# A change to a kernel

A Trainium2 kernel in raw Bass for eight cores. Each change is traced through the code before it is run; then its result is given, and at the end why.

## The reference

~~~python
import jax, jax.numpy as jnp
from jax import lax
import numpy as np
D_MODEL = 1024
BATCH = 8
SEQ = 2048
DEPTH = 1
DEC_BATCH = 16
DEC_SEQ = 64
PAST_LEN = 1024
CHUNK = 64
N_HEADS = 16
HEAD_DIM = 64
ATTN_DIM = N_HEADS * HEAD_DIM
CONV_DIM = 1024
CONV_WIDTH = 3
D_FF = 2816
Q_BLOCK = 128
N_MOD = 9
EPS = 1e-6
OFF_Q = 0
OFF_K = OFF_Q + ATTN_DIM
OFF_V = OFF_K + ATTN_DIM
OFF_F = OFF_V + ATTN_DIM
OFF_B = OFF_F + N_HEADS
OFF_C = OFF_B + CONV_DIM
OFF_X = OFF_C + CONV_DIM
OFF_GA = OFF_X + CONV_DIM
OFF_GC = OFF_GA + ATTN_DIM
IN_COLS = OFF_GC + CONV_DIM
MIX_DIM = ATTN_DIM
kernel_name = "fox_shortconv_macaron_adaln_stream"
def rmsnorm(x, g):
    xf = x.astype(jnp.float32)
    y = xf * lax.rsqrt(jnp.mean(xf * xf, axis=-1, keepdims=True) + EPS)
    return (y * g.astype(jnp.float32)).astype(x.dtype)
def modulate(h, shift, scale):
    return h * (1 + scale[:, None, :]) + shift[:, None, :]
def swiglu(h, w_in, w_out):
    a, b = jnp.split(h @ w_in, 2, axis=-1)
    return (jax.nn.silu(a) * b) @ w_out
def fox_attention(q, k, v, logf, past_k, past_v, past_logf):
    B, H, T, _ = q.shape
    P = past_k.shape[2]
    k_all = jnp.concatenate([past_k.astype(k.dtype), k], axis=2)
    v_all = jnp.concatenate([past_v.astype(v.dtype), v], axis=2)
    F = jnp.cumsum(jnp.concatenate([past_logf.astype(jnp.float32), logf], axis=-1), axis=-1)
    k_pos = jnp.arange(P + T)
    q_pos = P + jnp.arange(T)
    Fq = F[..., P:]
    scale = HEAD_DIM ** -0.5
    def attend(args):
        qb, Fqb, qpb = args
        s = jnp.einsum('bhqd,bhkd->bhqk', qb, k_all, preferred_element_type=jnp.float32) * scale
        s = s + (Fqb[..., :, None] - F[..., None, :])
        s = jnp.where(k_pos[None, :] <= qpb[:, None], s, -jnp.inf)
        p = jax.nn.softmax(s, axis=-1)
        return jnp.einsum('bhqk,bhkd->bhqd', p.astype(v_all.dtype), v_all)
    if T <= Q_BLOCK:
        return attend((q, Fq, q_pos))
    nb = T // Q_BLOCK
    qb = q.reshape(B, H, nb, Q_BLOCK, HEAD_DIM).transpose(2, 0, 1, 3, 4)
    Fqb = Fq.reshape(B, H, nb, Q_BLOCK).transpose(2, 0, 1, 3)
    qpb = q_pos.reshape(nb, Q_BLOCK)
    o = lax.map(attend, (qb, Fqb, qpb))
    return o.transpose(1, 2, 0, 3, 4).reshape(B, H, T, HEAD_DIM)
def short_conv(u, past_u, w):
    T = u.shape[1]
    up = jnp.concatenate([past_u.astype(u.dtype), u], axis=1)
    y = w[0] * up[:, 0:T]
    for j in range(1, CONV_WIDTH):
        y = y + w[j] * up[:, j:j + T]
    return y, up[:, -(CONV_WIDTH - 1):]
def encoder_layer(x, c, past_k, past_v, past_logf, past_u,
                  w_ada, b_ada, g_ffn1, w_ffn1_in, w_ffn1_out, g_mix, w_in, b_f,
                  conv_w, w_out, g_ffn2, w_ffn2_in, w_ffn2_out):
    B, T, _ = x.shape
    mod = jax.nn.silu(c) @ w_ada + b_ada
    sh1, sc1, gt1, sh2, sc2, gt2, sh3, sc3, gt3 = jnp.split(mod, N_MOD, axis=-1)
    h = modulate(rmsnorm(x, g_ffn1), sh1, sc1)
    x = x + 0.5 * gt1[:, None, :] * swiglu(h, w_ffn1_in, w_ffn1_out)
    h = modulate(rmsnorm(x, g_mix), sh2, sc2)
    z = h @ w_in
    def heads(a):
        return a.reshape(B, T, N_HEADS, HEAD_DIM).transpose(0, 2, 1, 3)
    q = heads(z[..., OFF_Q:OFF_K])
    k = heads(z[..., OFF_K:OFF_V])
    v = heads(z[..., OFF_V:OFF_F])
    logf = jax.nn.log_sigmoid((z[..., OFF_F:OFF_B] + b_f).astype(jnp.float32)).transpose(0, 2, 1)
    o_attn = fox_attention(q, k, v, logf, past_k, past_v, past_logf)
    o_attn = o_attn.transpose(0, 2, 1, 3).reshape(B, T, ATTN_DIM)
    u = z[..., OFF_C:OFF_X] * z[..., OFF_X:OFF_GA]
    conv_y, new_u = short_conv(u, past_u, conv_w)
    o_conv = z[..., OFF_B:OFF_C] * conv_y
    m = (jax.nn.sigmoid(z[..., OFF_GA:OFF_GC]) * o_attn
         + jax.nn.sigmoid(z[..., OFF_GC:IN_COLS]) * o_conv)
    x = x + gt2[:, None, :] * (m @ w_out)
    h = modulate(rmsnorm(x, g_ffn2), sh3, sc3)
    x = x + 0.5 * gt3[:, None, :] * swiglu(h, w_ffn2_in, w_ffn2_out)
    return x, k, v, logf, new_u
def setup_inputs(seed: int = 0) -> dict:
    key = jax.random.key(seed)
    ks = jax.random.split(key, 24)
    f32 = jnp.float32
    nrm = lambda k, s, sc: jax.random.normal(k, s, f32) * sc
    gain = lambda k, s: 1.0 + 0.05 * jax.random.normal(k, s, f32)
    return {
        "x_prompt": nrm(ks[0], (BATCH, SEQ, D_MODEL), 1.0),
        "x_sample": nrm(ks[1], (DEC_BATCH, DEC_SEQ, D_MODEL), 1.0),
        "cache_k": nrm(ks[2], (DEPTH, DEC_BATCH, N_HEADS, PAST_LEN, HEAD_DIM), 1.0),
        "cache_v": nrm(ks[3], (DEPTH, DEC_BATCH, N_HEADS, PAST_LEN, HEAD_DIM), 1.0),
        "cache_logf": jax.nn.log_sigmoid(2.5 + jax.random.normal(ks[4], (DEPTH, DEC_BATCH, N_HEADS, PAST_LEN), f32)),
        "state_conv": nrm(ks[5], (DEPTH, DEC_BATCH, CONV_WIDTH - 1, CONV_DIM), 1.0),
        "c_prompt": nrm(ks[6], (BATCH, D_MODEL), 1.0),
        "c_sample": nrm(ks[7], (DEC_BATCH, D_MODEL), 1.0),
        "w_ada": nrm(ks[8], (DEPTH, D_MODEL, N_MOD * D_MODEL), D_MODEL ** -0.5),
        "b_ada": nrm(ks[9], (DEPTH, N_MOD * D_MODEL), 0.02),
        "g_ffn1": gain(ks[10], (DEPTH, D_MODEL)),
        "w_ffn1_in": nrm(ks[11], (DEPTH, D_MODEL, 2 * D_FF), D_MODEL ** -0.5),
        "w_ffn1_out": nrm(ks[12], (DEPTH, D_FF, D_MODEL), D_FF ** -0.5),
        "g_mix": gain(ks[13], (DEPTH, D_MODEL)),
        "w_in": nrm(ks[14], (DEPTH, D_MODEL, IN_COLS), D_MODEL ** -0.5),
        "b_f": jax.random.uniform(ks[15], (DEPTH, N_HEADS), f32, 1.0, 4.0),
        "conv_w": nrm(ks[16], (DEPTH, CONV_WIDTH, CONV_DIM), CONV_WIDTH ** -0.5),
        "w_out": nrm(ks[17], (DEPTH, MIX_DIM, D_MODEL), MIX_DIM ** -0.5),
        "g_ffn2": gain(ks[18], (DEPTH, D_MODEL)),
        "w_ffn2_in": nrm(ks[19], (DEPTH, D_MODEL, 2 * D_FF), D_MODEL ** -0.5),
        "w_ffn2_out": nrm(ks[20], (DEPTH, D_FF, D_MODEL), D_FF ** -0.5),
        "g_final": gain(ks[21], (D_MODEL,)),
    }
def reference(x_prompt, x_sample, cache_k, cache_v, cache_logf, state_conv, c_prompt, c_sample,
              w_ada, b_ada, g_ffn1, w_ffn1_in, w_ffn1_out, g_mix, w_in, b_f, conv_w, w_out,
              g_ffn2, w_ffn2_in, w_ffn2_out, g_final):
    Bp = x_prompt.shape[0]
    empty_kv = jnp.zeros((Bp, N_HEADS, 0, HEAD_DIM), x_prompt.dtype)
    empty_f = jnp.zeros((Bp, N_HEADS, 0), jnp.float32)
    zero_u = jnp.zeros((Bp, CONV_WIDTH - 1, CONV_DIM), x_prompt.dtype)
    xp, xs = x_prompt, x_sample
    kp, vp, fp, up, ksm, vsm, fsm, usm = [], [], [], [], [], [], [], []
    for l in range(DEPTH):
        w = (w_ada[l], b_ada[l], g_ffn1[l], w_ffn1_in[l], w_ffn1_out[l], g_mix[l], w_in[l], b_f[l],
             conv_w[l], w_out[l], g_ffn2[l], w_ffn2_in[l], w_ffn2_out[l])
        xp, k_, v_, f_, u_ = encoder_layer(xp, c_prompt, empty_kv, empty_kv, empty_f, zero_u, *w)
        kp.append(k_); vp.append(v_); fp.append(f_); up.append(u_)
        xs, k_, v_, f_, u_ = encoder_layer(xs, c_sample, cache_k[l], cache_v[l], cache_logf[l],
                                           state_conv[l], *w)
        ksm.append(k_); vsm.append(v_); fsm.append(f_); usm.append(u_)
    y_prompt = rmsnorm(xp, g_final)
    y_sample = rmsnorm(xs, g_final)
    return (y_prompt, y_sample,
            jnp.stack(kp), jnp.stack(vp), jnp.stack(fp), jnp.stack(up),
            jnp.stack(ksm), jnp.stack(vsm), jnp.stack(fsm), jnp.stack(usm))
~~~

## The kernel

This version passes the check below. Parts that the changes do not touch are left out, as marked.

~~~python
import struct
import numpy as np
import concourse.bass as bass
import concourse.mybir as mybir
from concourse.bass_utils import run_bass_kernel_spmd
from contextlib import ExitStack
F32 = mybir.dt.float32
BF16 = mybir.dt.bfloat16
AF = mybir.ActivationFunctionType
ALU = mybir.AluOpType
NCORES = 8
D = 1024
NT = 2176
NPR = 2048
# ... lines 15 to 29 left out
MASKVAL = -30000.0
# ... lines 31 to 52 left out
class Prog:
# ... lines 54 to 69 left out
    def _collect(self, eng_sem, reads, writes, waits, is_pe):
        need = {}
        def add(tok):
# ... lines 73 to 79 left out
        for b in reads:
            add(b.w)
        for b in writes:
            add(b.w)
            for s, v in b.r.items():
                add((s, v))
        for t in waits:
            add(t)
        return need
    def _update(self, tok, reads, writes):
        s, v = tok
        for b in reads:
# ... lines 92 to 96 left out
    def _push(self, eng, fn, need, sem, tok):
        rec = (eng, fn, need, sem, tok)
        self.ops[eng].append(rec)
        self.order.append(rec)
    def op(self, eng, fn, reads=(), writes=(), waits=()):
        ex = [b for b in reads if b.excl]
        if ex:
            writes = list(writes) + [b for b in ex if b not in writes]
        s = self.esem[eng]
        if eng == "gpsimd" and s.count > 0:
            waits = list(waits) + [(s, s.count)]
        need = self._collect(s, reads, writes, waits, eng == "tensor")
        s.count += 1
        tok = (s, s.count)
        self._update(tok, reads, writes)
        self._push(eng, fn, need, s, tok)
        return tok
    def dma(self, eng, fn, reads=(), writes=(), waits=(), sem=None):
        if sem is None:
            lst = self.dsems.setdefault(eng, [])
            if len(lst) < 12:
                lst.append(Sem(self, "d_%s%d" % (eng, len(lst)), 16))
# ... lines 119 to 121 left out
        need = self._collect(None, reads, writes, waits, False)
# ... lines 123 to 127 left out
        self._update(tok, reads, writes)
# ... lines 129 to 138 left out
    def prune(self):
# ... lines 140 to 142 left out
        for eng, fn, need, sem, tok in self.order:
            st = state[eng]
            left = [(s, v) for s, v in need.items() if st.get(s, 0) < v]
            keep = []
            for s, v in left:
# ... lines 148 to 158 left out
                if not implied:
                    keep.append((s, v))
            for s, v in left:
                if st.get(s, 0) < v:
                    st[s] = v
                for s3, v3 in know.get((s, v), {}).items():
# ... lines 165 to 170 left out
            out[eng].append((fn, keep, sem))
# ... lines 172 to 188 left out
class Ring:
# ... lines 190 to 196 left out
    def add(self, key, slot, src, n):
        self.plan.append((key, slot, src, n))
# ... lines 199 to 209 left out
    def done(self, key):
        self.released.add(key)
        self.pump()
def build_program():
# ... lines 214 to 244 left out
    with ExitStack() as ctx:
        P = Prog(nc, ctx)
        RX = P.sb("RX", [128, XTOT], F32)
        H = P.sb("H", [128, 8, NT], BF16)
        RG = P.sb("RG", [128, 11 * NT], BF16)
# ... lines 250 to 257 left out
        ident_bf = P.sb("ident_bf", [128, 128], BF16)
        maskneg = P.sb("maskneg", [128, 128], BF16)
# ... lines 260 to 274 left out
        PB = [P.ps("pb%d" % i, [128, 512]) for i in range(8)]
        PBB = [Buf("pb%d" % i, excl=True) for i in range(8)]
# ... lines 277 to 305 left out
        PT = [RG[:, 8 * NT + i * 512:8 * NT + (i + 1) * 512] for i in range(4)]
# ... lines 307 to 318 left out
        XB = [[Buf("x%d_%d" % (k, t)) for t in range(5)] for k in range(8)]
# ... lines 320 to 323 left out
        B_const = Buf("const")
# ... lines 325 to 331 left out
        def alias_seed(bufs, srcs):
            toks = {}
            for sbuf in srcs:
# ... lines 335 to 337 left out
                for s_, v_ in sbuf.r.items():
                    toks[s_] = max(toks.get(s_, 0), v_)
            for b_ in bufs:
                for s_, v_ in toks.items():
# ... lines 342 to 352 left out
        def plan_j(name, w, j, slot):
            ring.add((name, j), slot, rows(w, j), 2048)
        def plan_ada(kind, slots):
            for q in range(4):
                ring.add(("ada", kind, q), slots[q], rows(w_ada, kind * 4 + q), 2048)
        def plan_wo(name, w, half, slots):
            for q in range(6):
                j0 = half * 11 + 2 * q
                nj = 2 if q < 5 else 1
                ring.add((name, half, q), slots[q],
# ... lines 363 to 387 left out
        for c in range(8):
            for g in range(4):
                ring.add(("in", c, g), aslots[(4 * c + g) % 6], rows(w_in, 4 * c + g), 2048)
        for q in range(4):
            ring.add(("wout", q), [3, 6, 4, 5][q],
# ... lines 393 to 401 left out
        def mm(items, reads, writes, skip=False):
            def fn(e, items=items):
                ins = None
                for (o, l, r, st, sp) in items:
# ... lines 406 to 410 left out
            return P.op("tensor", fn, reads=reads, writes=writes)
        def act(out, in_, func, reads, writes, bias=None, scale=None):
# ... lines 413 to 417 left out
            return P.op("scalar", lambda e: e.activation(out=out, in_=in_, func=func, **kw),
                        reads=reads, writes=writes)
        def vec(fn, reads, writes):
            return P.op("vector", fn, reads=reads, writes=writes)
# ... lines 422 to 449 left out
        P.op("gpsimd", lambda e: e.memset(ones_bf[:], 1.0), writes=[B_const])
        P.op("gpsimd", lambda e: e.memset(zer_bf[:], 0.0), writes=[B_const])
        P.op("gpsimd", lambda e: e.affine_select(out=ident_bf[:], in_=zer_bf[:], pattern=[[-1, 128]],
                                                  compare_op=ALU.not_equal, fill=1.0, base=0,
                                                  channel_multiplier=1), reads=[B_const], writes=[B_const])
        P.op("gpsimd", lambda e: e.affine_select(out=maskneg[:], in_=zer_bf[:], pattern=[[1, 128]],
                                                  compare_op=ALU.is_ge, fill=MASKVAL, base=0,
                                                  channel_multiplier=-1), reads=[B_const], writes=[B_const])
        for hh in range(2):
            P.op("gpsimd", lambda e, hh=hh: e.tensor_copy(out=mask2[:, hh * 64:(hh + 1) * 64], in_=maskneg[:, 0:64]),
                 reads=[B_const], writes=[B_const])
            P.op("gpsimd", lambda e, hh=hh: e.affine_select(
                out=mask2[:, 128 + hh * 64:192 + hh * 64], in_=zer_bf[:, 0:64], pattern=[[1, 64]],
                compare_op=ALU.is_ge, fill=MASKVAL, base=64, channel_multiplier=-1),
                reads=[B_const], writes=[B_const])
            P.op("gpsimd", lambda e, hh=hh: e.affine_select(
                out=mask2[:, 128 + hh * 64:192 + hh * 64], in_=mask2[:, 128 + hh * 64:192 + hh * 64],
                pattern=[[0, 64]], compare_op=ALU.is_ge, fill=MASKVAL, base=-64, channel_multiplier=1),
                reads=[B_const], writes=[B_const])
# ... lines 469 to 478 left out
        def split_rows(Nb, n, R, HM, bN, bR, bH):
            def pool(fn, reads, writes):
                return P.op("gpsimd", fn, reads=reads, writes=writes)
# ... lines 482 to 487 left out
        def cached_sum(s, hf):
            t0 = hf * 512
            P.dma("sync", lambda e: e.dma_start(out=cA[hf], in_=lfc[s, :, t0:t0 + 512]), writes=[B_cA[hf]])
            def body():
# ... lines 492 to 499 left out
                P.dma("sync", lambda e: e.dma_start(
                    out=fcd[:, :, s, t0:t0 + 512].rearrange("r h t -> h r t"), in_=cH), reads=[B_cH], writes=[b_])
                B_fcd.append(b_)
# ... lines 503 to 510 left out
        def ada_kind(kind):
            bank = stat_bank()
            for q in range(4):
# ... lines 514 to 518 left out
                items = []
                for j2 in range(2):
                    jj = 2 * q + j2
                    items += [(PB[bank][:, jj * 3:jj * 3 + 3], v[:, j2, k, :], CSB[:, k * 3:k * 3 + 3],
                               k == 0, k == 7) for k in range(8)]
                mm(items, [sb_, B_csb], [PBB[bank]])
# ... lines 525 to 527 left out
            vec(lambda e: e.tensor_tensor(out=MOD[:, sl24], in0=PB[bank][:, 0:24], in1=BADA[:, sl24], op=ALU.add),
                [PBB[bank], B_bada], [B_mod[kind]])
            if kind in (1, 4, 7):
                a = {1: 0, 4: 1, 7: 2}[kind]
                vec(lambda e: e.scalar_tensor_tensor(
                    out=DER[:, a * 24:(a + 1) * 24], in0=MOD[:, sl24], scalar=1.0,
                    in1=G3[:, a * 24:(a + 1) * 24], op0=ALU.add, op1=ALU.mult),
# ... lines 535 to 549 left out
        def n_stats(tb):
            n = TBS[tb][1]
            bank = nbank[tb] = stat_bank()
            mm([(PB[bank][:, 0:n], ones_bf[:], SQB[k][:, 0:n], k == 0, k == 7) for k in range(8)],
               B_sq + [B_const], [PBB[bank]])
            act(LNT[:, 0:n], PB[bank][:, 0:n], AF.Ln, [PBB[bank]], [B_lnt], bias=EPS, scale=1.0 / D)
            act(PB[bank][:, 0:n], LNT[:, 0:n], AF.Exp, [B_lnt], [PBB[bank]], scale=-0.5)
        def n_mod(tb, k, a_idx, sh_kind):
# ... lines 558 to 562 left out
            for (lo, ln_, seq_) in segs(tb):
                vec(lambda e, lo=lo, ln_=ln_, seq_=seq_: e.scalar_tensor_tensor(
                    out=TW[i][:, lo:lo + ln_], in0=x_[:, lo:lo + ln_], scalar=der_ap(a_idx, k, seq_),
                    in1=PB[bank][:, lo:lo + ln_], op0=ALU.mult, op1=ALU.mult),
                    [XB[k][tb], PBB[bank], B_der[a_idx]], [B_tw[i]])
            for (lo, ln_, seq_) in segs(tb):
                act(H[:, k, t0 + lo:t0 + lo + ln_], TW[i][:, lo:lo + ln_], AF.Identity,
                    [B_tw[i], B_mod[sh_kind]], [HB[k][tb]], bias=mod_ap(sh_kind, k, seq_), scale=1.0)
        def n_final(tb, k):
# ... lines 572 to 577 left out
            if k % 4 == 3:
                o = XOFF[tb] + (k - 3) * n
                out_toks.append(P.dma("sync", lambda e: e.dma_start(out=yT[:, o:o + 4 * n], in_=RX[:, o:o + 4 * n]),
                                      reads=[XB[q][tb] for q in range(k - 3, k + 1)]))
# ... lines 582 to 606 left out
        def out_evict(tb, mo, bank, gate_ap, gate_buf):
            x_ = xt(mo, tb)
            for (lo, ln_, seq_) in segs(tb):
                vec(lambda e, lo=lo, ln_=ln_, seq_=seq_: e.scalar_tensor_tensor(
                    out=x_[:, lo:lo + ln_], in0=PB[bank][:, lo:lo + ln_], scalar=gate_ap(mo, seq_),
                    in1=x_[:, lo:lo + ln_], op0=ALU.mult, op1=ALU.add),
# ... lines 613 to 646 left out
        def ada_slice(q):
            bank = (4, 5, 6, 4)[q]
            items = []
            rd = [B_csb]
            for i_, kind in enumerate((1, 0)):
                sl_, sb_ = ada_early[(kind, q)]
                rd.append(sb_)
                v = sl_.rearrange("p (j k n) -> p j k n", j=2, k=8)
                for j2 in range(2):
                    o = i_ * 6 + j2 * 3
                    items += [(PB[bank][:, o:o + 3], v[:, j2, k, :], CSB[:, k * 3:k * 3 + 3], k == 0, k == 7)
                              for k in range(8)]
            mm(items, rd, [PBB[bank]])
            for i_, kind in enumerate((1, 0)):
                sl_ = slice(kind * 24 + q * 6, kind * 24 + q * 6 + 6)
                vec(lambda e, sl_=sl_, i_=i_: e.tensor_tensor(
                    out=MOD[:, sl_], in0=PB[bank][:, i_ * 6:i_ * 6 + 6], in1=BADA[:, sl_], op=ALU.add),
                    [PBB[bank], B_bada], [B_mod[kind]])
            vec(lambda e: e.scalar_tensor_tensor(
                out=DER[:, q * 6:q * 6 + 6], in0=MOD[:, 24 + q * 6:30 + q * 6], scalar=1.0,
                in1=G3[:, q * 6:q * 6 + 6], op0=ALU.add, op1=ALU.mult), [B_mod[1], B_g3], [B_der[0]])
# ... lines 668 to 704 left out
        many = lambda what, lo, hi: [(what, k) for k in range(lo, hi)]
# ... lines 706 to 746 left out
        def spill_x(tb):
            n = TBS[tb][1]
            sl_ = slice(XOFF[tb], XOFF[tb] + 8 * n)
            spill[tb] = P.dma("sync", lambda e: e.dma_start(out=xs[:, sl_], in_=RX[:, sl_]),
                              reads=[XB[k][tb] for k in range(8)])
# ... lines 752 to 767 left out
        B_pt = [Buf() for _ in range(4)]
# ... lines 769 to 783 left out
        alias_seed(flat(MB) + B_pt + [B_u, B_upad, B_fhs[1], B_ft1s[1], B_ft2s[1]], allg)
# ... lines 785 to 794 left out
        def f_block(tb):
# ... lines 796 to 804 left out
            pend.add(bank)
            def logits():
                vec(lambda e: e.tensor_scalar(out=FT1[:, 0:n], in0=PB[bank][0:16, 0:n], scalar1=BFt[0:16, 0:1],
                                              scalar2=None, op0=ALU.add), [PBB[bank], B_bf], [B_ft1])
# ... lines 809 to 818 left out
            def last_sums():
                vec(lambda e: e.scalar_tensor_tensor(out=FLF[:, 0:n], in0=FT1[:, 0:n], scalar=0.0, in1=FT2[:, 0:n],
                                                     op0=ALU.min, op1=ALU.subtract), [B_ft1, B_ft2], [B_flf])
                out_toks.append(P.dma("sync", lambda e: e.dma_start(out=lfo[:, t0:t0 + n], in_=FLF[:, 0:n]),
                                      reads=[B_flf]))
# ... lines 824 to 836 left out
                P.dma("gpsimd", lambda e: e.dma_start(out=fd[:, :, t0:t0 + n].rearrange("r h t -> h r t"),
                                                    in_=FH[:, :, 0:n]), reads=[B_fh], writes=[B_fd[tb]])
# ... lines 839 to 846 left out
        def row_loads(c):
            st = c % 2
            q_ = "gpsimd" if c == 0 else "sync"
            P.dma(q_, lambda e: e.dma_start(out=q_aug[st][64:65, :, :], in_=fd[0:1, 2 * c:2 * c + 2, :]),
                  reads=B_fd + [B_qone[st]], writes=[B_qrow[st]])
            P.dma(q_, lambda e: e.dma_start(out=k_aug[st][65:68, :, :], in_=fd[:, 2 * c:2 * c + 2, :]),
                  reads=B_fd + [B_kone[st]], writes=[B_krow[st]])
        def cache_loads(c):
# ... lines 855 to 859 left out
            for s in range(2):
                P.dma("sync", lambda e, s=s: e.dma_start(
                    out=kc_aug[65:68, s, :, :], in_=fcd[:, 2 * c:2 * c + 2, s, :]),
                    reads=B_fcd + [B_kcone], writes=[B_kcrow[s]])
# ... lines 864 to 866 left out
        def later(n, fn):
            due.append((gs[0] + n, fn))
# ... lines 869 to 881 left out
        def proj_units(c, g, half, tb, evict, mark=None, last=False):
            t0, n = TBS[tb]
            st = {}
            def part(lo, hi):
# ... lines 886 to 888 left out
                mm([(PB[b][:, 0:n], v[:, half, k, :], H[:, k, t0:t0 + n], k == 0, k == 7) for k in range(lo, hi)],
# ... lines 890 to 893 left out
            def u2():
# ... lines 895 to 897 left out
                pend.add(st["b"])
                later(1, lambda: (evict(st["b"]), pend.discard(st["b"])))
                if mark is not None:
                    marks.add(mark)
            cost = 4 * n / 512.0
            return [(cost, u1), (cost, u2)]
        def v_units(c, tg, last=False):
            tiles = list(range(tg * 4, min(17, tg * 4 + 4)))
            st_ = c % 2
            box = {}
            def part(tl):
                sl_, sb_ = ring.get(("in", c, 0))
                v = sl_.rearrange("p (a k n) -> p a k n", a=2, k=8)
                b = box["b"]
# ... lines 912 to 916 left out
            def evict():
                b = box["b"]
# ... lines 919 to 926 left out
                out_toks.append(P.dma("sync", lambda e: e.dma_start(
                    out=vo[c * 128:(c + 1) * 128, tiles[0] * 128:(tiles[0] + nt_) * 128],
                    in_=STG[i][:, 0:nt_ * 128]), reads=[B_stg[i]]))
            def u1():
                box["b"] = nxt_of("p", P_BANKS)
# ... lines 932 to 934 left out
            def fin():
                if last:
                    ring.done(("in", c, 0))
                pend.add(box["b"])
                later(1, lambda: (evict(), pend.discard(box["b"])))
# ... lines 940 to 945 left out
        def k_units(c, tb):
            st_ = c % 2
            t0, n = TBS[tb]
            def evict(b):
# ... lines 950 to 956 left out
                out_toks.append(P.dma("sync", lambda e: e.dma_start(
                    out=kTo[c * 128:(c + 1) * 128, t0:t0 + n], in_=STG[i][:, 0:n]), reads=[B_stg[i]]))
# ... lines 959 to 986 left out
        def conv_units(c):
# ... lines 988 to 990 left out
                    out=U[:, 2050:2182].rearrange("p (s r) -> p s r", s=2)[:, :, 0:2], in_=sctv[:, c, :, :]),
                    [B_sct], [B_u])
            for tb in range(5):
                t0, n = TBS[tb]
                def ev_c(b, tb=tb, n=n):
                    if tb == 0:
                        pads()
                    act(TW[T_C][:, 0:n], PB[b][:, 0:n], AF.Copy, [PBB[b]], [B_tw[T_C]])
                def ev_x(b, tb=tb, t0=t0, n=n):
                    if tb < 4:
                        vec(lambda e: e.tensor_tensor(out=U[:, 2 + t0:2 + t0 + n], in0=PB[b][:, 0:n],
                                                      in1=TW[T_C][:, 0:n], op=ALU.mult),
                            [PBB[b], B_tw[T_C]], [B_u])
                        w = 512
                    else:
                        vec(lambda e: e.tensor_tensor(
                            out=U[:, 2050:2182].rearrange("p (s r) -> p s r", s=2)[:, :, 2:66],
                            in0=PB[b][:, 0:128].rearrange("p (s r) -> p s r", s=2),
                            in1=TW[T_C][:, 0:128].rearrange("p (s r) -> p s r", s=2), op=ALU.mult),
                            [PBB[b], B_tw[T_C]], [B_u])
                        vec(lambda e: e.tensor_copy(
                            out=cvv[:, c, :, :],
                            in_=U[:, 1984:2182].rearrange("p (s r) -> p s r", s=3)[:, :, 64:66]), [B_u], [B_cvo])
                        w = 130
                    o = UOFF[tb]
                    cy = TW[T_CY]
                    vec(lambda e: e.tensor_scalar(out=cy[:, 0:w], in0=U[:, o:o + w], scalar1=CWH[:, c * 3:c * 3 + 1],
                                                  scalar2=None, op0=ALU.mult), [B_u, B_cwh], [B_tw[T_CY]])
                    for j in (1, 2):
                        vec(lambda e, j=j: e.scalar_tensor_tensor(
                            out=cy[:, 0:w], in0=U[:, o + j:o + j + w], scalar=CWH[:, c * 3 + j:c * 3 + j + 1],
                            in1=cy[:, 0:w], op0=ALU.mult, op1=ALU.add), [B_u, B_tw[T_CY], B_cwh], [B_tw[T_CY]])
                def ev_b(b, n=n, tb=tb):
                    cy = TW[T_CY]
                    if tb < 4:
                        vec(lambda e: e.tensor_tensor(out=TW[T_M][:, 0:n], in0=PB[b][:, 0:n], in1=cy[:, 0:n],
                                                      op=ALU.mult), [PBB[b], B_tw[T_CY]], [B_tw[T_M]])
                    else:
                        vec(lambda e: e.tensor_tensor(
                            out=TW[T_M][:, 0:128].rearrange("p (s r) -> p s r", s=2),
                            in0=PB[b][:, 0:128].rearrange("p (s r) -> p s r", s=2),
                            in1=cy[:, 0:132].rearrange("p (s r) -> p s r", s=2)[:, :, 0:64], op=ALU.mult),
                            [PBB[b], B_tw[T_CY]], [B_tw[T_M]])
                def ev_g(b, n=n, tb=tb, t0=t0):
                    act(TW[T_GC][:, 0:n], PB[b][:, 0:n], AF.Tanh, [PBB[b]], [B_tw[T_GC]], scale=0.5)
                    first = (c, tb) not in attn_done
                    conv_done.add((c, tb))
                    if first:
                        vec(lambda e: e.scalar_tensor_tensor(
                            out=mv[:, c, t0:t0 + n], in0=TW[T_GC][:, 0:n], scalar=1.0, in1=TW[T_M][:, 0:n],
                            op0=ALU.add, op1=ALU.mult), [B_tw[T_GC], B_tw[T_M]], [MB[c][tb]])
                    else:
                        vec(lambda e: e.scalar_tensor_tensor(
                            out=TW[T_M][:, 0:n], in0=TW[T_GC][:, 0:n], scalar=1.0, in1=TW[T_M][:, 0:n],
                            op0=ALU.add, op1=ALU.mult), [B_tw[T_GC], B_tw[T_M]], [B_tw[T_M]])
                        vec(lambda e: e.tensor_tensor(
                            out=mv[:, c, t0:t0 + n], in0=TW[T_M][:, 0:n], in1=mv[:, c, t0:t0 + n], op=ALU.add),
                            [B_tw[T_M], MB[c][tb]], [MB[c][tb]])
                lst = tb == 4
                units += proj_units(c, 2, 0, tb, ev_c)
                units += proj_units(c, 2, 1, tb, ev_x, last=lst)
                units += proj_units(c, 3, 1, tb, ev_b)
                units += proj_units(c, 3, 0, tb, ev_g, last=lst)
            return units
        def kv_units(c):
            units = []
            for tb in range(5):
                units += k_units(c, tb)
                units += v_units(c, tb, last=(tb == 4))
            return units
        def prompt_steps(c, qb, hh, o_box):
            st_ = c % 2
            qa, ka, va = q_aug[st_], k_aug[st_], v_ext[st_]
            q0 = qb * 512
            nt_ = 4 * qb + 4
            steps = []
            for i in range(nt_):
                r = i - 4 * qb
                lo = max(r, 0) * 128
                box = {}
# ... lines 1071 to 1084 stand in the diff
                        o_box["b"] = nxt_of("o", O_BANKS)
                    ob = o_box["b"]
                    ov = PB[ob][:, 0:264].rearrange("p (j d) -> p j d", j=4)
                    p = box["p"]
                    items = [(ov[:, j, 0:65], PT[p][:, j * 128:(j + 1) * 128], va[:, i, hh, 0:65],
                              i == 0 and j == 0, i == 4 * qb + j) for j in range(lo // 128, 4)]
                    mm(items, [B_v[st_][i // 4], B_vone[st_], B_pt[p]], [PBB[ob]], skip=True)
                    if i == nt_ - 1:
                        finish(c, qb, hh, ob)
                steps.append(((512 - lo) / 512.0 + 0.25, S, E, V))
            return steps
        obx = {}
        def finish(c, qb, hh, ob):
            if hh == 0:
                obx[(c, qb)] = rot["ob"] % 2
                rot["ob"] += 1
            x_ = obx[(c, qb)]
            rr = (qb + hh) % 2
            ov = PB[ob][:, 0:264].rearrange("p (j d) -> p j d", j=4)
            rc = REC[:, rr * 4:rr * 4 + 4]
            vec(lambda e: e.reciprocal(out=rc, in_=ov[:, :, 64]), [PBB[ob]], [B_rec[rr]])
            vec(lambda e: e.tensor_tensor(out=OB[x_][:, :, hh * 64:(hh + 1) * 64], in0=ov[:, :, 0:64],
                                          in1=rc.unsqueeze(2).to_broadcast([128, 4, 64]), op=ALU.mult),
                [PBB[ob], B_rec[rr]], [B_ob[x_]])
            if hh == 1:
                later(3, lambda: transpose_out(c, qb, x_, 4))
        def transpose_out(c, tb, x_, nt_):
            b = nxt_of("p", P_BANKS)
            pv = PB[b][:, 0:256].bitcast(BF16)
            def fn(e):
                ins = None
                for j in range(nt_):
                    ins = e.transpose(pv[:, j * 128:(j + 1) * 128], OB[x_][:, j, :], ident_bf[:])
                return ins
            P.op("tensor", fn, reads=[B_ob[x_], B_const], writes=[PBB[b]])
            pend.add(b)
            later(1, lambda: (gate_out(c, tb, b), pend.discard(b)))
        def gate_out(c, tb, b):
            t0, n = TBS[tb]
            while ("ga", c, tb) not in marks:
                side_one()
            run_due_for_ga(c, tb)
            pv = PB[b][:, 0:256].bitcast(BF16)
            first = (c, tb) not in conv_done
            attn_done.add((c, tb))
            if first:
                vec(lambda e: e.scalar_tensor_tensor(
                    out=mv[:, c, t0:t0 + n], in0=TA[:, t0:t0 + n], scalar=1.0, in1=pv[:, 0:n],
                    op0=ALU.add, op1=ALU.mult), [B_ta[tb], PBB[b]], [MB[c][tb]])
            else:
                vec(lambda e: e.scalar_tensor_tensor(
                    out=TW[T_A][:, 0:n], in0=TA[:, t0:t0 + n], scalar=1.0, in1=pv[:, 0:n],
                    op0=ALU.add, op1=ALU.mult), [B_ta[tb], PBB[b]], [B_tw[T_A]])
                vec(lambda e: e.tensor_tensor(out=mv[:, c, t0:t0 + n], in0=TW[T_A][:, 0:n],
                                              in1=mv[:, c, t0:t0 + n], op=ALU.add),
                    [B_tw[T_A], MB[c][tb]], [MB[c][tb]])
        ga_evicted = set()
        def run_due_for_ga(c, tb):
            assert (c, tb) in ga_evicted, (c, tb)
        def sample_steps(c, s, x_box):
            st_ = c % 2
            qa, ka, va = q_aug[st_], k_aug[st_], v_ext[st_]
            qc = NPR + SQ * s
            o_box = {}
            steps = []
            for part in range(3):
                box = {}
                def S(part=part, box=box):
                    b = box["b"] = nxt_of("s", S_BANKS)
                    if part < 2:
                        items = [(PB[b][:, (i * 2 + hh) * 64:(i * 2 + hh + 1) * 64],
                                  kc_aug[0:68, s, hh, (part * 4 + i) * 128:(part * 4 + i + 1) * 128],
                                  qa[0:68, hh, qc:qc + SQ], True, True) for i in range(4) for hh in range(2)]
                        mm(items, [B_kc, B_kcrow[s], B_kcone] + [B_q[st_][hh][4] for hh in range(2)] +
                           [B_qrow[st_], B_qone[st_]], [PBB[b]])
                    else:
                        items = [(PB[b][:, hh * 64:(hh + 1) * 64], ka[0:68, hh, NPR:NPR + 128],
                                  qa[0:68, hh, qc:qc + SQ], hh == 0, False) for hh in range(2)]
                        items.append((PB[b][:, 0:128], ident_bf[:], mask2[:, s * 128:(s + 1) * 128], False, True))
                        mm(items, [B_k[st_][hh][4] for hh in range(2)] + [B_q[st_][hh][4] for hh in range(2)] +
                           [B_krow[st_], B_kone[st_], B_qrow[st_], B_qone[st_], B_const], [PBB[b]], skip=True)
                def E(part=part, box=box):
                    w = 512 if part < 2 else 128
                    p = box["p"] = rot["pt"] % 4
                    rot["pt"] += 1
                    act(PT[p][:, 0:w], PB[box["b"]][:, 0:w], AF.Exp, [PBB[box["b"]]], [B_pt[p]])
                def V(part=part, box=box):
# ... lines 1172 to 1174 left out
                    p = box["p"]
                    if part < 2:
                        items = [(PB[ob][:, 0:132], PT[p][:, i * 128:(i + 1) * 128],
                                  vc_ext[:, s, part * 4 + i, :, :].rearrange("p h d -> p (h d)"),
                                  part == 0 and i == 0, False) for i in range(4)]
                        mm(items, [B_vc, B_vcone, B_pt[p]], [PBB[ob]])
                    else:
                        mm([(PB[ob][:, 0:132], PT[p][:, 0:128], va[:, 16, :, :].rearrange("p h d -> p (h d)"),
                             False, True)], [B_v[st_][4], B_vone[st_], B_pt[p]], [PBB[ob]])
                        sample_finish(c, s, ob, x_box)
                steps.append((1.0 if part < 2 else 0.4, S, E, V))
# ... lines 1186 to 1211 left out
        def ga_wrap(c, tb):
            us = ga_units(c, tb)
            def ev_mark(c=c, tb=tb):
                ga_evicted.add((c, tb))
# ... lines 1216 to 1275 left out
        for c in range(8):
            xb = {}
            for qb in range(4):
# ... lines 1279 to 1281 left out
                if qb == 0:
                    for s in range(2):
                        all_steps += [(c,) + s_ for s_ in sample_steps(c, s, xb)]
                    all_steps.append((c, 0.0, None, None, lambda c=c: (cache_loads(c + 1) if c < 7 else None)))
# ... lines 1286 to 1351 left out
        out_toks.append(P.dma("sync", lambda e: e.dma_start(out=cvo, in_=CVO[:, :]), reads=[B_cvo]))
# ... lines 1353 to 1366 left out
        alias_seed(allg, flat(MB) + B_pt + [B_u, B_upad])
# ... lines 1368 to 1396 left out
def _prep(x_prompt, x_sample, cache_k, cache_v, cache_logf, state_conv, c_prompt, c_sample,
# ... lines 1398 to 1416 left out
    for c in range(8):
        for g in groups:
            t = np.stack([wk[:, :, o + c * 128:o + (c + 1) * 128] for o in g], axis=0)
            parts.append(t.transpose(2, 0, 1, 3).reshape(128, 2048))
# ... lines 1421 to 1431 left out
    for c in range(NCORES):
# ... lines 1433 to 1445 left out
        in_maps.append(m)
# ... lines 1447 to 1488 left out
~~~

## The check

Each version is built for the chip and then run in the instruction-level simulator with its race detector on. The run must end, and the outputs must be finite and agree with the reference within bounds. A version can fail by a data race, a semaphore race, a deadlock, NaN or inf, wrong values, a read of memory that it has not written, or a refusal by the build. The simulator fills memory that was never written with NaN and refuses most reads of bytes that still belong to an earlier tile. The race detector takes semaphore waits and drains, with what follows from them, as order. Queue order serves between TensorE's matmuls and transposes, except in the row-tile case below; on another engine it does not order a compute instruction's write after an earlier compute instruction's read, whatever the distance. It also counts as data races, when nothing orders them, two engines on one PSUM bank and 32-partition quadrant, reads included; two matmuls from different row tiles of one tiling mode into one bank and quadrant; and two Pool instructions in which different Q7 cores both read or both write the same 16 partitions, the cores being counted from each operand's start partition. A wait on an engine's compute instruction covers its earlier compute instructions. Most reads of SBUF or PSUM bytes last written under another tensor's name are refused, padding included.

## Change 1, to the kernel above

~~~diff
--- before.py
+++ after.py
@@ -1071,14 +1071,16 @@
                 def S(i=i, r=r, lo=lo, box=box):
                     b = box["b"] = nxt_of("s", S_BANKS)
                     items = [(PB[b][:, lo:512], ka[0:68, hh, i * 128:(i + 1) * 128],
-                              qa[0:68, hh, q0 + lo:q0 + 512], True, r < 0)]
-                    if r >= 0:
-                        items.append((PB[b][:, lo:lo + 128], ident_bf[:], maskneg[:], False, True))
+                              qa[0:68, hh, q0 + lo:q0 + 512], True, True)]
                     mm(items, [B_k[st_][hh][i // 4], B_krow[st_], B_kone[st_], B_q[st_][hh][qb], B_qrow[st_],
                                B_qone[st_], B_const], [PBB[b]])
-                def E(lo=lo, box=box):
+                def E(r=r, lo=lo, box=box):
                     p = box["p"] = rot["pt"] % 4
                     rot["pt"] += 1
+                    if r >= 0:
+                        dg = PB[box["b"]][:, lo:lo + 128]
+                        vec(lambda e: e.tensor_tensor(out=dg, in0=dg, in1=maskneg[:], op=ALU.add),
+                            [PBB[box["b"]], B_const], [PBB[box["b"]]])
                     act(PT[p][:, lo:512], PB[box["b"]][:, lo:512], AF.Exp, [PBB[box["b"]]], [B_pt[p]])
                 def V(i=i, lo=lo, box=box):
                     if i == 0:
~~~

### Trace

1. The diff, hunk by hunk, all inside `prompt_steps`.
- `S`: the score matmul into `PB[b][:, lo:512]` now has flags `True, True`. The second matmul `ident_bf x maskneg` (for `r >= 0`) is removed. The read and write lists are unchanged.
- `E`: takes `r`. For `r >= 0` one VectorE `tensor_tensor` adds `maskneg` (SBUF, bf16, [128,128]) in place onto `dg = PB[box["b"]][:, lo:lo+128]` (PSUM, fp32), with reads `[PBB[b], B_const]` and writes `[PBB[b]]`. The `Exp` follows as before.

2. Is the value the same? The removed matmul added `ident.T @ maskneg = maskneg` to columns `lo:lo+128`. The new line adds the same tile to the same columns. `maskneg` keeps 0 where column minus partition is >= 0 and holds `MASKVAL` elsewhere; partitions are keys and columns queries. The bf16 rounding of -30000 is the same stored value in both versions, and the exp of a score near -30000 is 0 either way. The arithmetic matches.

3. Loop by hand.
- qb=0: `nt_=4`, i=0..3, r=0..3, lo=0,128,256,384; `dg` is 0:128, 128:256, 256:384, 384:512.
- qb=2: i=0..7 give r=-8..-1, lo=0, no add; i=8..11 give r=0..3.
- qb=3, i=15: r=3, lo=384, `dg` = 384:512, the end of the 512-column bank.
Every `dg` lies inside `lo:512`, which `S` wrote with start set, on 128 partitions since `ka[..., i*128:(i+1)*128]` has 128 columns. No unwritten byte is read.

4. Closures. `r=r` and `lo=lo` bind per trip. `dg` is a local of each call of `E`, so the lambda captures that call's slice even if it runs late. `box["b"]` is set in `S`, and the old `E` already depended on it at the same point.

5. Operand legality. The Trainium skill page "PSUM — Partial Sum Buffer" states that a VectorE instruction may take at most one tensor input from PSUM and that VectorE writes to PSUM must have a 4-byte dtype. Here `in0` is PSUM, `in1` is SBUF, and the output is the un-bitcast bank of 512 columns, which `act` already writes in `n_stats`. The dtype argument of `P.ps` is left out; 512 columns per bank and the later `.bitcast(BF16)` fit fp32. Byte offsets are `lo*4` = 0, 512, 1024, 1536, all aligned. With only one SBUF input, the different-quadrant hang pattern cannot arise. The overlap of output and input is exact, not partial.

6. Matmul to vector add: ordered? `_collect` runs `add(b.w)` for reads and writes, and `PBB[b].w` is the token of the `S` matmul, so VectorE waits on the TensorE semaphore. The body of `add` and part of `prune` are left out.

7. Vector add to `Exp`: a bank conflict between VectorE and ScalarE? The add lists `PBB[b]` in writes, and `_update` follows in `op`; its body is left out. The `act` reads `PBB[b]`, so `add(b.w)` picks up the vector token. The vector token itself follows the matmul wait, so columns `lo+128:512` are covered as well. `excl=True` turns the `act` read into a write of the buffer, so the next `S` on that bank waits on the `act` token, and through it on the add.

8. `maskneg` read by a new engine. GpSimd writes it with `writes=[B_const]`; each GpSimd op waits on the previous one through `waits + [(s, s.count)]`. The add lists `B_const` in reads, so it waits on the last writer of `B_const`, which comes after the `affine_select`. The name is the same tensor `maskneg`, all 128 x 128 elements written.

9. Written-bits. The vector write leaves the bits alone, and no matmul accumulates on the bank between the add and the `Exp`. The next users start with the first flag set: `True, True` in `S`, and `hh == 0` in sample part 2, whose second matmul overwrites cleared columns. Each prompt group now opens and closes in one instruction, so none stays open when VectorE reads.

10. Deadlock? Every wait names a token of an op already pushed, and each engine's list is filled in push order, so waits point backwards only. The add's neighbours on VectorE (`finish`, evictions, `gate_out`) touch other banks under their own buffers. The removed matmul sat inside the same `mm` op, so the TensorE count of `S` stays one and no wait leaves with it. VectorE gains 16 heads x 4 x 4 = 256 increments, and tokens are computed from `s.count`. No space is added.

11. Weighing. No fault was found. The riskiest new access is the VectorE read-modify-write of the score bank between TensorE and ScalarE, closed by `[PBB[box["b"]], B_const], [PBB[box["b"]]]` together with `add(b.w)` in `_collect`. The version should pass.

Verdict before the run: it passes the check (chance of passing: 90 in 100).

### Result

The version passed the check. It also gave the right result on a Trainium2 chip.

## Why change 1 passed

A near version produced NaN or inf:

~~~text
NonfiniteError: dt.float32@pb0_set:[[512, 128], [1, 512]]_acted has 6 nonfinite elements, 0.0091552734375%
~~~

From that version to this one:

~~~diff
--- before.py
+++ after.py
@@ -1078,10 +1078,9 @@
                     p = box["p"] = rot["pt"] % 4
                     rot["pt"] += 1
+                    if r >= 0:
+                        dg = PB[box["b"]][:, lo:lo + 128]
+                        vec(lambda e: e.tensor_tensor(out=dg, in0=dg, in1=maskneg[:], op=ALU.add),
+                            [PBB[box["b"]], B_const], [PBB[box["b"]]])
                     act(PT[p][:, lo:512], PB[box["b"]][:, lo:512], AF.Exp, [PBB[box["b"]]], [B_pt[p]])
-                    if r >= 0:
-                        P.op("gpsimd", lambda e: e.affine_select(
-                            out=PT[p][:, lo:lo + 128], in_=PT[p][:, lo:lo + 128], pattern=[[1, 128]],
-                            compare_op=ALU.is_ge, fill=0.0, base=0, channel_multiplier=-1),
-                            reads=[B_pt[p]], writes=[B_pt[p]])
                 def V(i=i, lo=lo, box=box):
                     if i == 0:
~~~

The weak place is the `Exp` on a diagonal block (`r >= 0`), where columns `lo:lo+128` hold scores of keys later than the query. In the reference the term `Fq - F` turns positive there, so an unmasked score can be large. The added `tensor_tensor(out=dg, in0=dg, in1=maskneg[:], op=ALU.add)` lowers those entries by about 30000 before `act`, as the removed matmul did. The rule comes from the code: the mask must reach the score before the exponential. Listing `PBB[box["b"]]` as read and written makes `_collect` place the add after the matmul and the `Exp` after the add.

The near version lacked this add and zeroed `PT` with `affine_select` only after the `Exp`. The message reports nonfinite values in the activation of `pb0`, float32, 128 x 512: 6 of 65536 is 0.00916%. In a prompt step the full 512 columns mean `lo = 0`. Steps with `r < 0` have no future keys, so this is likely an `r = 0` step, with overflow among entries still to be masked. The message does not name the step. The later `fill=0.0` might have replaced those values on a chip; no such run is shown.

The trace in hindsight. The forecast was right. Steps 2 and 7 decided it: the same mask on the same columns, ordered before the `Exp`.

Steps 6, 7 and 10 rested on left-out bodies (`add`, `_update`, `prune`, the emitter); the pass settles these for this version. Step 5 inferred fp32 for the bank, which `dt.float32@pb0_set` in the near version's message confirms. Step 10's "touch other banks" rested on bank lists that are not printed. The trace did not name overflow as the thing the add's position prevents.

To carry over. When a causal mask is moved to another engine in an attention whose scores carry a cumulative forget bias, check that it still lands on the scores before the `Exp`, since unmasked future entries can overflow. Check also that the moved instruction declares the PSUM bank as read and written.
